# Conditioned convolution and gated feed-forward layer using seven-product block matrix products

A Trainium2 kernel in Tile, and a series of changes to it. Each change is traced through the code, then its result is given.

The kernel runs the phases `in`, `out`, `gu` and `down`, each a block matrix product made of the seven products P1 to P7 over halves of tokens, depth and outputs. Most operands are split into a rounded F32R part, copied by ScalarE, and a remainder, subtracted by VectorE; TensorE multiplies into PSUM banks, and sums of squares give the normalisation factors. Work is emitted slot by slot: `schedule` ties a step to a slot, and `later` and `run` delay a step by a number of slots in `waiting`. Each engine keeps its program order, and data dependencies between engines follow the order of emission. Buffers rotate by tag, with 17 `big` slots, 10 `tmp` slots and 8 PSUM banks.

## The inputs

The reference program's inputs, by name, type and shape:

~~~text
x: float32 [1, 2048, 1024]
c: float32 [1, 1024]
ada_w: float32 [1, 1024, 6144]
ada_b: float32 [1, 6144]
norm_gains: float32 [1, 4, 1024]
conv_w_in: float32 [1, 1024, 3072]
conv_w: float32 [1, 3, 1024]
conv_w_out: float32 [1, 1024, 1024]
attn_w_qkv: float32 [0, 1024, 3072]
attn_rel_bias: float32 [0, 16, 513]
attn_w_out: float32 [0, 1024, 1024]
ffn_w_gate_up: float32 [1, 1024, 5632]
ffn_w_down: float32 [1, 2816, 1024]
~~~

## The kernel

This version passes the check below. Parts that the changes do not touch are left out, as marked.

~~~python
from contextlib import ExitStack
from functools import partial
import numpy as np
import concourse.bass as bass
import concourse.tile as tile
from concourse import mybir
from concourse._compat import with_exitstack
F32 = mybir.dt.float32
F32R = mybir.dt.float32r
AF = mybir.ActivationFunctionType
ALU = mybir.AluOpType
P = 128
D = 1024
T = 2048
FF = 2816
KD = D // P
NF = FF // P
FH = NF // 2
EPS = 1e-6
CH = 512
NU = 2
KQ = FH // 2
QW = KQ * 2 * P
PARTS = ((0, 512), (512, 1024), (1024, QW))
LEAD = 3
UNSPLIT = {"P5": "c"}
EARLY = 5
WHOLE, BLOCKS, SUMS, HIGH, LOW = 5, 9, 7, 5, 4
X_LOAD, X_HIGH, X_LOW = 6, 4, 3
GU1_EARLY = 0
INNER_AT = (8, 74, 89, 104, 119, 162, 186)
INNER_EVERY = (9, 5, 5, 5, 5, 8, 8)
NBIG, NWP, NRAW, NTMP, NRB = 17, 7, 16, 10, 2
VB, VG, VW, VC = 0, 48, 80, 104
FEATURES = {"P1": "A11", "P2": "A12", "P3": "S4", "P4": "A22", "P5": "S1", "P6": "S2", "P7": "S3"}
LEAD_TURN = ("P1", "P2", "P7", "P6", "P5", "P3", "P4")
STEP_TURN = ("P1", "P2", "P6", "P5", "P3", "P7", "P4")
OUTER_TURN = ("P1", "P6", "P7", "P4", "P5", "P2", "P3")
INNER_TURN = ("P1", "P7", "P6", "P4", "P5", "P2", "P3")
EARLY_TURN = ("P1", "P2", "P6", "P7", "P5", "P4", "P3")
FIRST_OF = {"P1": "11", "P7": "22", "P6": "21", "P3": "12"}
SECOND_OF = {"P2": "11", "P5": "22", "P4": "21"}
LAST_OF = {"P2": "11", "P5": "22", "P4": "21", "P3": "12"}
PLAIN = {"P2": 0, "P3": 0, "P7": 1, "P4": 1}
RAW_BLOCK = {"P1": 0, "P2": 3, "P3": 2}
# ... lines 46 to 62 left out
):
    nc = tc.nc
    class Engine:
        def __init__(self, engine):
            self.engine = engine
        def __getattr__(self, op):
            f = getattr(self.engine, op)
            def emit(*args, **kwargs):
                return tc.keep_in_program_order(f(*args, **kwargs))
            return emit
    V, A, PE, G, SP = map(Engine, (nc.vector, nc.scalar, nc.tensor, nc.gpsimd, nc.sync))
    const = ctx.enter_context(tc.tile_pool(name="const", bufs=1))
    bigs, pairs, raws, sb = (ctx.enter_context(tc.tile_pool(name=n, bufs=1)) for n in ("bigs", "pairs", "raws", "sb"))
    dram = ctx.enter_context(tc.tile_pool(name="dram", bufs=1, space=bass.MemoryType.DRAM))
    ps = ctx.enter_context(tc.tile_pool(name="ps", bufs=1, space=bass.MemoryType.PSUM))
    def big(name, dt=F32):
        return bigs.tile([P, 4, CH], dt, tag="big", bufs=NBIG, name=name)
    def raw(name):
        return raws.tile([P, CH], F32, tag="raw", bufs=NRAW, name=name)
    def pair(name):
        return pairs.tile([P, 2, CH], F32, tag="wp", bufs=NWP, name=name)
    def tmp(name):
        return sb.tile([P, CH + 2], F32, tag="tmp", bufs=NTMP, name=name)
    def small(n, name):
        return sb.tile([P, n], F32, tag="small", bufs=16, name=name)
    def bank(name):
        return ps.tile([P, CH], F32, tag="mm", bufs=8, name=name)
    now = [0]
    waiting = []
    def later(slots, f):
        waiting.append((now[0] + slots, len(waiting), f))
    def run(gen):
        def step():
            n = next(gen, None)
            if n is not None:
                later(n, step)
        step()
    def due():
        while True:
            ready = [w for w in waiting if w[0] <= now[0]]
            if not ready:
                return
# ... lines 105 to 107 left out
    def spare_bank():
        s = slots[min(int(now[0]), len(slots) - 1)]
        return s.ph.kind in ("in", "gu") or s.op not in ("P1", "P2")
    vt = const.tile([P, 112 + 24], F32, name="vt")[:, :112]
    A.dma_start(vt, vec)
    ident = const.tile([P, P], F32, name="ident")
# ... lines 114 to 117 left out
    one = const.tile([P, P], F32, name="one")
    V.memset(one, 1.0)
    mean = const.tile([P, 1], F32, name="mean")
    V.memset(mean, 1.0 / D)
    mhalf = const.tile([P, 4], F32, name="mhalf")
    V.memset(mhalf, -0.5)
    carry = const.tile([P, KD, 2], F32, name="carry")
    V.memset(carry, 0.0)
    cact = const.tile([P, KD], F32, name="cact")
    A.activation(cact, vt[:, VC : VC + KD], AF.Silu)
    mA = [const.tile([P, KD], F32, name=f"mA{i}") for i in range(2)]
    mB = [const.tile([P, KD], F32, name=f"mB{i}") for i in range(2)]
    mG = [const.tile([P, KD], F32, name=f"mG{i}") for i in range(2)]
    def col(t, k):
        return t[:, k : k + 1]
    def columns(row, r, n=4):
        A.copy(r[0:1, : n * P], row[0:1, : n * P])
        for c in range(n):
            PE.transpose(row[:, c : c + 1], r[0:1, c * P : (c + 1) * P], ident[0:1, 0:1])
    def mods_later(ms, pace):
        s2 = {(m, h): sb.tile([P, KD], F32, tag="ms", bufs=4, name=f"ms{m}_{h}") for m in ms for h in range(2)}
        for h in range(2):
            half = slice(h * CH, (h + 1) * CH)
            row = raw(f"c{ms[0]}_{h}")
            SP.dma_start(row, c_row[:, half].to_broadcast((P, CH)))
            todo = [(m, n) for m in ms for n in range(KD)]
            tiles = {}
            def load(i, half=half, todo=todo, tiles=tiles):
                if i < len(todo):
                    m, n = todo[i]
                    tiles[i] = raw(f"ada{m}_{half.start}_{n}")
                    SP.dma_start(tiles[i], ada[m - 1, n][:, half])
            load(0)
            yield pace
            load(1)
            yield pace
            A.activation(row, row, AF.Silu)
            load(2)
            yield pace
            for i, (m, n) in enumerate(todo):
                load(i + 3)
                t = tiles.pop(i)
                V.tensor_tensor_reduce(t, t, row, 1.0, 0.0, ALU.mult, ALU.add, col(s2[m, h], n))
                yield pace
        for m in ms:
            i, which = m // 3, m % 3
            t = small(KD, f"mf{m}")
            V.tensor_tensor(t, s2[m, 0], s2[m, 1], ALU.add)
            b = vt[:, VB + m * KD : VB + (m + 1) * KD]
            if which == 0:
                V.tensor_tensor(mB[i], t, b, ALU.add)
            else:
                V.tensor_tensor(t, t, b, ALU.add)
                g = VG + (2 * i + which - 1) * KD
                if which == 1:
                    V.scalar_tensor_tensor(mA[i], t, 1.0, vt[:, g : g + KD], ALU.add, ALU.mult)
                else:
                    V.tensor_tensor(mG[i], t, vt[:, g : g + KD], ALU.mult)
            yield 1
    def root(v, name):
        q = sb.tile([P, 4], F32, tag="q", bufs=8, name=name + "q")
        G.tensor_tensor(q, v, mhalf, ALU.pow)
        yield 1
        return q
    def at_once(gen):
        while True:
            try:
                next(gen)
            except StopIteration as e:
                return e.value
    def diagonal(q, name):
        dg = tmp(name + "d")
        for t in range(4):
            V.tensor_scalar(dg[:, t * P : (t + 1) * P], ident, q[:, t : t + 1], None, ALU.mult)
        return dg
    def spread(dg, name):
        ps_ = bank(name + "b")
        PE.matmul(ps_, one, dg[:, :CH], start=True, stop=True)
        rb = sb.tile([P, CH], F32, tag="rb", bufs=NRB, name=name + "r")
        A.copy(rb, ps_)
        return rb
    def spread_later(q, name, put, lag=4):
        dg = diagonal(q, name)
        yield lag
        put(spread(dg, name))
    def keep_row(q, name, lag=8, E=A):
        row = scratch([CH], name + "w")
        later(lag, lambda: E.dma_start(row.rearrange("(p t) -> p t", t=4), q))
        return row
    def repeat_later(row, name, put, lag=8):
        rb = sb.tile([P, CH], F32, tag="rb", bufs=NRB, name=name + "r")
        SP.dma_start(rb, row.rearrange("(a n) -> a n", a=1).to_broadcast((P, CH)))
        yield lag
        put(rb)
    def norm_of_sums(acc, name):
        st = bank(name + "s")
        for t in range(4):
            PE.matmul(st[:, t : t + 1], acc[:, t * P : (t + 1) * P], mean, start=True, stop=True)
        v = small(4, name + "v")
        V.tensor_scalar(v, st[:, :4], EPS, None, ALU.add)
        yield 1
        return (yield from root(v, name))
    def norm_of_rows(g, name, put):
        s = [small(4, f"{name}a{i}") for i in range(2)]
        rows = [(t, i) for t in range(4) for i in range(2)]
        xr = {}
        def load(k):
            if k < len(rows):
                t, i = rows[k]
                xr[k] = raw(f"xr{g}{t}{i}")
                r0 = g * CH + t * P
                SP.dma_start(xr[k], x[r0 : r0 + P, i * CH : (i + 1) * CH])
# ... lines 230 to 243 left out
    def scratch(shape, name):
        return dram.tile(shape, F32, name=name)
# ... lines 246 to 253 left out
    def width(kind, grp):
        return CH
# ... lines 256 to 260 left out
    class Blocks:
        NEEDS = {"P1": ("11",), "P2": ("21",), "P7": ("12", "22"), "P6": ("12", "22", "11+")}
        AFTER = {"P5": ("P2", "P6")}
        FROM = {"11": 0, "12": 1, "22": 2, "21": 3, "11+": 0}
        def __init__(self, kind, grp):
            self.kind, self.grp, self.b, self.split, self.summed = kind, grp, {}, {}, set()
        def load(self, op):
            for i in self.NEEDS.get(op, ()):
                if i not in self.b:
                    self.b[i] = load_block(self.kind, self.grp, self.FROM[i])
# ... lines 271 to 280 left out
        def operand(self, op):
            return self.b[{"P1": "11", "P2": "21", "P3": "22", "P4": "21", "P5": "11+", "P6": "11+", "P7": "12"}[op]]
    class Between(Blocks):
        TURN = ("P1", "P3", "P5", "P2", "P7", "P6", "P4")
        NEEDS = {"P1": ("11",), "P3": ("22",), "P5": ("12",), "P2": ("21",)}
        AFTER = {"P5": ("P1",), "P6": ("P5",), "P4": ("P2",)}
# ... lines 287 to 296 left out
        def operand(self, op):
            return self.b[{"P1": "11", "P3": "22", "P5": "11", "P2": "21", "P7": "12", "P6": "11", "P4": "21"}[op]]
    class Single:
        AFTER = {}
        def __init__(self, kind, grp, cols):
            self.kind, self.grp, self.cols = kind, grp, cols
        def load(self, op):
            self.t = raw(f"{self.kind}{self.grp}{op}")[:, : self.cols.stop - self.cols.start]
            if op in ("P1", "P2", "P3"):
                src = weights[self.kind][self.grp, {"P1": 0, "P2": 3, "P3": 2}[op]]
            else:
                src = kept[self.kind, self.grp, op]
            SP.dma_start(self.t, src[:, self.cols])
        def sum(self, op):
            pass
        def operand(self, op):
            return self.t
# ... lines 314 to 365 left out
    def all_inner_sums(op, first, every, pace, E):
        for o in ("P5", "P7", "P6", "P4"):
            inner_w[op, o] = scratch([P, QW], f"qdown{op}{o}")
        for n, (c0, c1) in enumerate(PARTS):
            schedule(first + n * every, lambda c0=c0, c1=c1: run(inner_sums(op, c0, c1, pace, E)))
        schedule(first + len(PARTS) * every - 1, lambda: run(inner_rest(op, E)))
    def feature_sums(o, m, pace, lag, E):
        def load(u, k):
            t = raw(f"x{o}{u}{k}")
            SP.dma_start(t, act_d[u][o][:, k, :])
            return t
        def store(i, t):
            A.dma_start(inner_d[o][i][:, m, :], t)
        x21, x22 = load(1, m), load(1, KQ + m)
        yield pace
        x11 = load(0, m)
        yield pace
        E.tensor_tensor(x22, x21, x22, ALU.add)
        later(lag, partial(store, "S1", x22))
        x12 = load(0, KQ + m)
        yield pace
        E.tensor_tensor(x21, x11, x21, ALU.subtract)
        later(lag, partial(store, "S3", x21))
        yield pace
        E.tensor_tensor(x11, x22, x11, ALU.subtract)
        later(lag, partial(store, "S2", x11))
        yield pace
        E.tensor_tensor(x12, x12, x11, ALU.subtract)
        later(lag, partial(store, "S4", x12))
    class Piece:
        AFTER = {}
        def __init__(self, op, i, part):
            self.op, self.i, self.part, self.split = op, i, part, {}
            self.n = 4 * P if part < 2 or i in PLAIN else 2 * P
        def load(self, _):
            op, i = self.op, self.i
            c0, c1 = PARTS[self.part]
            src = outer_w[op][RAW_BLOCK[i]] if i in RAW_BLOCK else inner_w[op, i]
            self.t = raw(f"down{op}{i}")
            SP.dma_start(self.t[:, : c1 - c0], src[:, c0:c1])
            if self.n > c1 - c0:
                rest = rest_w[op] if i == "P4" else outer_w[op][4][:, : 2 * P] if i == "P2" else outer_w[op][4][:, 2 * P :]
                SP.dma_start(self.t[:, c1 - c0 : self.n], rest)
        def sum(self, op):
            pass
        def operand(self, op):
            return self.t[:, : self.n]
    class Weight:
        def __init__(self, kind, grp, op, of, keep=False, ks=None, whole_words=False):
            self.whole_words = whole_words
            self.kind, self.grp, self.op, self.of, self.keep = kind, grp, op, of, keep
# ... lines 417 to 427 left out
        def blocks(self):
            if self.of:
                self.of.load(self.op)
        def sums(self):
            if self.of:
                for op in self.of.AFTER.get(self.op, ()):
                    advance("low", self.of.split[op].place)
                self.of.sum(self.op)
        def high(self):
            if self.of:
                self.t = self.of.operand(self.op)
                if self.whole_words:
                    return
                self.w = pair(f"{self.kind}{self.grp}{self.op}")
                A.copy(self.w[:, 0, : self.n].bitcast(F32R), self.t)
        def low(self):
            if self.of and not self.whole_words:
                w, n = self.w, self.n
                V.tensor_tensor(w[:, 1, :n].bitcast(F32R), self.t, w[:, 0, :n], ALU.subtract)
                if self.keep:
                    kept[self.key] = scratch([P, 2, CH], f"k{self.kind}{self.grp}{self.op}")
                    E, lag = (SP, 1) if self.kind == "gu" else (A, 2)
                    later(lag, lambda: E.dma_start(kept[self.key][:, :, :n], w[:, :, :n]))
# ... lines 451 to 494 left out
    def lockstep(ph):
        turn = [("P1", 0), ("P2", 0), ("P1", 1), ("P2", 1)] + [(op, 0) for op in STEP_TURN[2:]]
        return [Slot(ph, n, op, sub) for op, sub in turn for n in range(4)]
    def nested(ph):
        return [Step(ph, op, i, part) for op in OUTER_TURN
                for i in (EARLY_TURN if op == OUTER_TURN[0] else INNER_TURN) for part in range(len(PARTS))]
    class Group:
# ... lines 502 to 521 left out
        def after(self, op):
# ... lines 523 to 540 left out
            if op in ("P5", "P7") and {"P5", "P7"} <= self.done:
                V.tensor_tensor(self.c22, self.pd, self.c22, ALU.add)
                self.ready("22")
        def ready(self, c):
            self.done.add(c)
            getattr(self, "ready_" + self.what)(c)
# ... lines 547 to 559 left out
        def ready_C(self, c):
            self.ready_c(c, 4)
# ... lines 562 to 567 left out
            def rest():
                V.scalar_tensor_tensor(t, u[:, 1 : CH + 1], w(1), t, ALU.mult, ALU.add)
                V.scalar_tensor_tensor(t, u[:, 0:CH], w(0), t, ALU.mult, ALU.add)
# ... lines 571 to 608 left out
        def last_g(self):
            ph, k = self.ph, self.i % FH
            V.tensor_tensor(self.act(1), self.c21, self.c22, ALU.mult)
            if self.i >= FH:
                place = k if k == FH - 1 else k // 2 + KQ * (k % 2)
                later(1, partial(store_operands, act_d[ph.u], place, ("A11", ph.y[k][:, 0, :]), ("A12", ph.y[k][:, 2, :])))
                run(sums(ph.y[k], act_d[ph.u], place, f"{self.name}s"))
        def ready_z(self, c):
            ph = self.ph
            tok, n = {"11": (0, self.i), "12": (0, self.i + 4), "21": (1, self.i), "22": (1, self.i + 4)}[c]
            z = ph.z(tok, n)
            if c == "12":
                A.copy(z, self.pa)
            ph.tiles_done[tok] += 1
            add_square(ph.acc, tok, z, f"{ph.name}q{tok}{n}")
            ph.tile_ready(tok, n, z)
            if ph.tiles_done[tok] == KD:
                ph.half_ready(tok)
    def add_square(acc, key, z, name, E=V, lag=1, in_turn=True):
        def square(t):
            if in_turn:
                A.activation(t[:, :CH].rearrange("p (t n) -> p n t", t=4), z.rearrange("p (n t) -> p n t", t=4), AF.Square)
            else:
                A.activation(t[:, :CH], z, AF.Square)
        if key not in acc:
            acc[key] = tmp(name)
            square(acc[key])
        else:
            sq = tmp(name)
            square(sq)
            later(lag, lambda: E.tensor_tensor(acc[key][:, :CH], acc[key][:, :CH], sq[:, :CH], ALU.add))
    def store_operands(d, k, *os):
        for o, src in os:
            SP.dma_start(d[o][:, k, :], src)
    stay = [{} for _ in range(NU)]
    def sums(t, d, k, name, own=None):
        s1, s2, s4 = (tmp(f"{name}{i}")[:, :CH] for i in (1, 2, 4))
        store = partial(store_operands, d, k)
        yield 1
# ... lines 648 to 667 left out
        store(("S4", s4))
    def high(t, kn, name):
        hi = big(name + "h", F32R)
        A.copy(hi[:, :kn, :], t[:, :kn, :])
        return hi
    def low(t, hi, kn, name=None):
        lo = big(name + "l", F32R) if name else t.bitcast(F32R)
        V.tensor_tensor(lo[:, :kn, :], t[:, :kn, :], hi[:, :kn, :].bitcast(F32), ALU.subtract)
        return hi, lo
    def scaled(t, i, kk, rb, k4):
        V.scalar_tensor_tensor(t[:, k4, :], t[:, k4, :], col(mA[i], kk * 4 + k4), rb, ALU.mult, ALU.mult)
    def shifted(t, i, kk, k4):
        A.activation(t[:, k4, :], t[:, k4, :], AF.Identity, bias=col(mB[i], kk * 4 + k4))
    class Features:
        def __init__(self, ph, src, rb, i):
            self.ph, self.src, self.rb, self.i, self.t, self.hi = ph, src, rb, i, {}, {}
            self.place = {"a": (0, 0), "b": (0, 1), "c": (1, 0), "d": (1, 1)}
        def load(self, *keys):
            for key in keys:
                self.t[key] = big(f"{self.ph.name}{key}")
                self.src(self.t[key], *self.place[key])
        def scale(self, key, k4s=range(4)):
            tok, kk = self.place[key]
            for k4 in k4s:
                scaled(self.t[key], self.i, kk, self.rb[tok], k4)
        def shift(self, key, k4s=range(4)):
            for k4 in k4s:
                shifted(self.t[key], self.i, self.place[key][1], k4)
        def s1(self):
            V.tensor_tensor(self.t["c"], self.t["c"], self.t["d"], ALU.add)
        def s4(self):
            V.tensor_tensor(self.t["b"], self.t["b"], self.t["a"], ALU.subtract)
        SOURCE = {"A11": "a", "A12": "b", "S3": "e", "S2": "a", "S1": "c", "S4": "b", "A22": "d"}
        def high(self, op):
            self.hi[op] = high(self.t[self.SOURCE[op]], 4, self.ph.name + op)
        def low(self, op):
            self.ph.A[op, 0] = low(self.t[self.SOURCE[op]], self.hi[op], 4, self.ph.name + op)
        def upper(self, op, shift=False, less=None, k4s=range(4)):
            t, name = self.t[self.SOURCE[op]], self.ph.name + op
            if k4s[0] == 0:
                self.ph.A[op, 0] = big(name + "h", F32R), big(name + "l", F32R)
            A_ = self.ph.A[op, 0]
            for k4 in k4s:
                if shift:
                    self.shift(self.SOURCE[op], (k4,))
                if less:
                    a, b = (self.t[x] for x in less)
                    V.tensor_tensor(t[:, k4, :], a[:, k4, :], b[:, k4, :], ALU.subtract)
                A.copy(A_[0][:, k4, :], t[:, k4, :])
        def s3(self):
            self.t["e"] = big(f"{self.ph.name}e")
            self.upper("S3", less=("a", "c"))
        def lower(self, op, k4s):
            t, (hi, lo) = self.t[self.SOURCE[op]], self.ph.A[op, 0]
            for k4 in k4s:
                V.tensor_tensor(lo[:, k4, :], t[:, k4, :], hi[:, k4, :].bitcast(F32), ALU.subtract)
    def normalized(f, at, early):
        for op, off, step in (
            ("P1", -12, partial(f.load, "a")), ("P1", -9, partial(f.scale, "a")),
            ("P1", -7, partial(f.upper, "A11", True, k4s=(0, 1))), ("P1", -6, partial(f.lower, "A11", (0, 1))),
            ("P1", -6, partial(f.upper, "A11", True, k4s=(2, 3))), ("P1", -5, partial(f.lower, "A11", (2, 3))),
            ("P2", -11, partial(f.load, "b")), ("P2", -9, partial(f.scale, "b", (0, 1))),
            ("P2", -8, partial(f.scale, "b", (2, 3))),
            ("P2", -7, partial(f.upper, "A12", True)), ("P2", -6, partial(f.lower, "A12", (0, 1))),
            ("P2", -5, partial(f.lower, "A12", (2, 3))),
            ("P7", -11, partial(f.load, "c")), ("P7", -8, partial(f.scale, "c")), ("P7", -7, partial(f.shift, "c")),
            ("P7", -6, f.s3), ("P7", -5, partial(f.lower, "S3", (0, 1))), ("P7", -4, partial(f.lower, "S3", (2, 3))),
            ("P6", -12, partial(f.load, "d")), ("P6", -7, partial(f.scale, "d")), ("P6", -6, partial(f.shift, "d")),
            ("P6", -5, f.s1), ("P6", -4, partial(f.upper, "S2", less=("c", "a"))),
            ("P6", -4, partial(f.lower, "S2", (0, 1))), ("P6", -3, partial(f.lower, "S2", (2, 3))),
            ("P5", -6, partial(f.high, "S1")), ("P5", -5, partial(f.low, "S1")),
            ("P3", -8, f.s4), ("P3", -5, partial(f.high, "S4")), ("P3", -4, partial(f.low, "S4")),
            ("P4", -7, partial(f.high, "A22")), ("P4", -6, partial(f.low, "A22")),
        ):
            at(op, off - early, step)
    def loaded(ph, slots, first):
        d = y_d[ph.u]
        tiles = {}
        for n, s in enumerate(slots):
            if s.n == 0:
                op = FEATURES[s.op]
                k0 = 0
                k = slice(s.ks[0], s.ks[-1] + 1)
                name = f"{ph.name}{op}{s.key}"
                if (op, s.key) not in tiles:
                    tiles[op, s.key] = {}
                def load(op=op, k0=k0, k=k, t=tiles[op, s.key], name=name):
                    if not t:
                        t[0] = big(name)
                    SP.dma_start(t[0][:, k, :], d[op][:, k0 + k.start : k0 + k.stop, :])
                def upper(k=k, t=tiles[op, s.key], name=name):
                    if len(t) < 2:
                        t[1] = big(name + "h", F32R)
                    A.copy(t[1][:, k, :], t[0][:, k, :])
                def lower(op=op, key=s.key, k=k, t=tiles[op, s.key]):
                    lo = t[0].bitcast(F32R)
                    V.tensor_tensor(lo[:, k, :], t[0][:, k, :], t[1][:, k, :].bitcast(F32), ALU.subtract)
                    ph.A[op, key] = t[1], lo
                if op in ("A11", "A12", "S1", "S2"):
                    if s.sub == 0:
                        def last(t=tiles[op, s.key], name=name):
                            if not t:
                                t.update({0: big(name), 1: big(name + "h", F32R)})
                            return [x[:, KD // 2 - 1, :] for x in (t[1], t[0].bitcast(F32R))]
                        def upper_of(src, last=last):
                            A.copy(last()[0], src)
                        def lower_of(src, last=last):
                            hi, lo = last()
                            V.tensor_tensor(lo, src, hi.bitcast(F32), ALU.subtract)
# ... lines 777 to 786 left out
    def streamed(ph, steps, first):
# ... lines 788 to 795 left out
        for j in range(0, len(tiles), 4):
# ... lines 797 to 800 left out
            def load(four=four, t=t, j=j):
                t[0] = big(f"down0x{j}")
                x = 0
                while x < len(four):
                    _, op, i, k = four[x]
                    m = sum(four[y][1:3] == (op, i) for y in range(x, len(four)))
                    o = FEATURES[op]
                    if i in ("P1", "P2", "P4"):
                        src = act_d[i == "P4"][o][:, (0 if i == "P1" else KQ) + k :][:, :m, :]
                    else:
                        src = inner_d[o][FEATURES[i]][:, k : k + m, :]
                    SP.dma_start(t[0][:, x : x + m, :], src)
                    x += m
            def upper(t=t, m=len(four), j=j):
                t[1] = big(f"down0x{j}h", F32R)
                A.copy(t[1][:, :m, :], t[0][:, :m, :])
            def lower(t=t, m=len(four)):
                t[2] = t[0].bitcast(F32R)
                V.tensor_tensor(t[2][:, :m, :], t[0][:, :m, :], t[1][:, :m, :].bitcast(F32), ALU.subtract)
            n = four[0][0]
            sums = any(op == "P1" and i in ("P5", "P6", "P7") and k == KQ - 1 for _, op, i, k in four)
            ready = 2 if sums else -X_LOAD
            schedule(first + max(n - X_LOAD, ready), load)
            schedule(first + max(n - X_HIGH, ready + 1), upper)
            schedule(first + max(n - X_LOW, ready + 2), lower)
    def rest(ph, op, u, at):
        t = {}
        ph.at[op, "rest", u] = t, 0
        wide = lambda x: x.rearrange("p (a n) -> p a n", a=1)
        def load():
            t[0] = wide(raw(f"down0r{op}{u}"))
            SP.dma_start(t[0], act_d[u][FEATURES[op]][:, FH - 1 :, :])
        def upper():
            t[1] = wide(raw(f"down0r{op}{u}h")).bitcast(F32R)
            A.copy(t[1], t[0])
        def lower():
            t[2] = t[0].bitcast(F32R)
            V.tensor_tensor(t[2], t[0], t[1].bitcast(F32), ALU.subtract)
        schedule(at - 6, load)
        schedule(at - 4, upper)
        schedule(at - 3, lower)
    phases = [Phase(k, u) for k, u in (("in", 0), ("out", 0), ("in", 1), ("out", 1),
                                       ("gu", 0), ("gu", 1), ("down", 0))]
# ... lines 844 to 855 left out
    def schedule(slot, f):
        events.setdefault(max(slot, 0), []).append(f)
# ... lines 858 to 890 left out
    BEFORE = {"low": "high", "high": "sums", "sums": "blocks"}
# ... lines 892 to 898 left out
    def supply(i):
        for step, (_, ahead) in steps.items():
            advance(step, position[i + ahead])
    rb1 = {}
    def put(d, key, rb):
        d[key] = rb
    def after_out(ph, tok):
# ... lines 906 to 914 left out
        def load(k):
            z, xt = raw(f"zz{u}{tok}{k}"), raw(f"xx{u}{tok}{k}")
            SP.dma_start(z, z_d[u][tok][:, k, :])
            SP.dma_start(xt, xt_d[u * 2 + tok, k // 4][:, (k % 4) * CH : (k % 4 + 1) * CH])
            tiles[k] = z, xt
# ... lines 920 to 923 left out
        for k in range(KD):
            if k + 2 < KD:
                load(k + 2)
            z, xt = tiles.pop(k)
            V.scalar_tensor_tensor(z, z, col(mG[0], k), rb[0], ALU.mult, ALU.mult)
            V.tensor_tensor(xt, xt, z, ALU.add)
            later(2, partial(add_square, acc, 0, xt, f"nq{u}{tok}{k}"))
            later(3, partial(A.dma_start, x1_d[u][tok][:, k, :], xt))
            yield 2
        yield 7
        q = yield from norm_of_sums(acc[0], f"m{u}{tok}")
        rb1[u, tok] = keep_row(q, f"m{u}{tok}")
    def after_down(ph, u, tok):
        rb = {}
        if (u, tok) == LAST:
            yield 1
            yield from last_half(ph)
            return
        xt = {}
        def load(k):
            if tok:
                xt[k] = tmp(f"down0xo{u}{tok}{k}")[:, :CH]
                SP.dma_start(xt[k], x1_d[u][tok][:, k, :])
            elif k % 4 == 0:
                t = big(f"down0xo{u}{tok}{k}")
                SP.dma_start(t, x1_d[u][tok][:, k : k + 4, :])
                xt.update({k + i: t[:, i, :] for i in range(4)})
        def tile(k, lag):
            z = ph.z(u, tok, k)
            V.tensor_tensor(z, z, rb[0], ALU.mult)
            V.tensor_tensor(xt[k], xt[k], z, ALU.add)
            later(lag, partial(A.dma_start, out_tile(u, tok, k), xt[k]))
        if not tok:
            load(0)
            load(4)
            yield 4.5
            q = at_once(norm_of_sums(ph.acc[u, tok], f"o{u}{tok}"))
            yield 1
            dg = diagonal(q, f"o{u}{tok}")
            yield 1
            rb[0] = spread(dg, f"o{u}{tok}")
            ph.tiles = [partial(tile, k, 0.5) for k in range(KD)]
            return
        yield 6
        q = yield from norm_of_sums(ph.acc[u, tok], f"o{u}{tok}")
        yield from spread_later(q, f"o{u}{tok}", partial(put, rb, 0), 3)
        if not u:
            yield 7
        load(0)
        load(1)
        yield 2
        for k in range(KD):
            if k + 2 < KD:
                load(k + 2)
            tile(k, 2.5)
            yield 1.5
    LAST = (0, 0)
    def out_tile(u, tok, k):
        return out[u * 2 + tok, k // 4][:, (k % 4) * CH : (k % 4 + 1) * CH]
    ON_PE, ON_POOL, LAST_TURN = (0, 1, 2, 3), (5, 6), (4, 0, 5, 1, 2, 6, 3, 7)
    def sums_of_squares(ph, sq, first):
        for t in range(4):
            PE.matmul(col(ph.st, t + 4 * first), sq[:, t * P : (t + 1) * P], mean, start=True, stop=True)
    def all_but_one(ph):
        ph.st = bank("lasts")
        sums_of_squares(ph, ph.acc[LAST], True)
    def last_half(ph):
        u, tok = LAST
        sums = {}
        def fill():
            if ph.tiles:
                ph.tiles.pop(0)()
        def add_x(k):
            sums[k] = bank(f"lastx{k}")
            PE.matmul(sums[k], ident, ph.xt[k], start=True, stop=False, skip_group_check=True)
        v = small(4, "lastv")
        V.tensor_scalar(v, ph.st[:, 4:8], EPS, None, ALU.add)
        for k in ON_PE[:2]:
            add_x(k)
        sums_of_squares(ph, ph.sq, False)
        for k in ON_PE[2:]:
            add_x(k)
        fill()
        V.tensor_tensor(v, v, ph.st[:, :4], ALU.add)
        steps = root(v, "last")
        next(steps)
        fill()
        q = at_once(steps)
        dg = tmp("lastd")
        b, warm = bank("lastb"), bank("lastw")
        for t in range(4):
            c = slice(t * P, (t + 1) * P)
            V.tensor_scalar(dg[:, c], ident, q[:, t : t + 1], None, ALU.mult)
            PE.matmul(b[:, c], one, dg[:, c], start=True, stop=True)
        for _ in range(2):
            PE.matmul(warm, one, dg[:, :CH], start=True, stop=True)
        for k in LAST_TURN:
            z, xt = ph.z(u, tok, k), ph.xt[k]
            V.tensor_tensor(z, z, b, ALU.mult)
            if k in ON_PE:
                PE.matmul(sums[k], ident, z, start=False, stop=True, skip_group_check=True)
                A.copy(xt, sums[k])
                A.dma_start(out_tile(u, tok, k), xt)
            else:
                (G if k in ON_POOL else V).tensor_tensor(xt, xt, z, ALU.add)
                SP.dma_start(out_tile(u, tok, k), xt)
        while ph.tiles:
            fill()
        yield
    def before_last(ph):
        ph.xt = {}
        for k in range(KD):
            ph.xt[k] = raw(f"xl{k}")
            SP.dma_start(ph.xt[k], x1_d[LAST[0]][LAST[1]][:, k, :])
    def inner_products(ph):
        ph.tiles_done = {(u, tok): 0 for u in range(NU) for tok in range(2)}
        ph.sum, ph.bank, parts = {}, {}, {}
        def tile_of(name, u, n):
            if (name, u) not in ph.sum:
                ph.sum[name, u] = big(f"down0z{name}{u}")
            return ph.sum[name, u][:, n, :]
        def four(u, tok, h):
            return ph.sum[{(0, 0): "C11", (0, 1): "C12", (1, 0): "C21", (1, 1): "C22"}[tok, h], u]
        def z(u, tok, k):
            return four(u, tok, k // 4)[:, k % 4, :]
        def done(u, tok, k):
            t = z(u, tok, k)
            ph.tiles_done[u, tok] += 1
            n = ph.tiles_done[u, tok]
            scaled_z = partial(A.activation, t, t, AF.Copy, scale=col(mG[1], k))
            if (u, tok) == LAST and n == KD:
                ph.sq = tmp("lastq")
                A.activation(ph.sq[:, :CH], t, AF.Square)
                scaled_z()
            else:
                late = not tok and n >= KD - 2
                later(0 if late else 1, partial(add_square, ph.acc, (u, tok), t, f"down0q{u}{tok}{k}",
                                               V, 1 if tok else 0.5, False))
                later(1 if late else 2, scaled_z)
                if (u, tok) == LAST and n == KD - 1:
                    later(1.5, partial(all_but_one, ph))
            if n == KD:
                run(after_down(ph, u, tok))
        def evict(op, i, g):
            t = ph.bank[op, i][g]
            c = FIRST_OF.get(i) or SECOND_OF[i]
            u, n = int(c[0]) - 1, g + 2 * (int(c[1]) - 1)
            to, base = {"P1": ("C11", None), "P6": ("C12", "C11"), "P7": ("C22", "C12"), "P4": ("C21", "C22"),
                        "P5": ("C12", "C12"), "P2": ("C11", "C11"), "P3": ("C12", "C12")}[op]
            dst = tile_of(to, u, n)
            if op == "P5" and u:
# ... lines 1075 to 1090 left out
            if LAST_OF.get(i) == c and op in ("P2", "P3", "P5", "P4"):
                tok, up = {"P2": (0, 0), "P3": (0, 1), "P5": (1, 1), "P4": (1, 0)}[op]
                done(u, tok, n + 4 * up)
        def product(s, only=None):
            op, i = s.op, s.i
            kind = {"P2": "pb", "P7": "pd", "P4": "pd"}.get(i, "pa")
# ... lines 1097 to 1121 left out
        def z(tok, n, ph=ph):
            if (tok, n // 4) not in ph.zt:
                ph.zt[tok, n // 4] = big(f"{ph.name}z{tok}{n // 4}")
            return ph.zt[tok, n // 4][:, n % 4, :]
        def tile_ready(tok, n, zt, ph=ph):
            later(1, partial(SP.dma_start, z_d[ph.u][tok][:, n, :], zt))
        def half_ready(tok, ph=ph):
            run(after_out(ph, tok))
        ph.z, ph.tile_ready, ph.half_ready = z, tile_ready, half_ready
    def from_xt(u):
        return lambda t, tok, kk: SP.dma_start(t, xt_d[u * 2 + tok, kk].rearrange("p (a b) -> p a b", a=4))
    def start():
# ... lines 1134 to 1136 left out
        s2 = [sb.tile([P, KD], F32, tag="ms", bufs=4, name=f"ms1_{h}") for h in range(2)]
# ... lines 1138 to 1153 left out
        def squares(tok, rs):
            if tok not in sq:
                sq[tok] = small(4, f"a{tok}")
            for r in rs:
                t = pair_of(xr[tok][r // 2], r % 2)
                A.activation(t, t, AF.Square, scale=1.0 / 32.0, accum_out=col(sq[tok], r))
        def factor(tok, meanwhile=lambda: None):
            v = small(4, f"v{tok}")
            V.tensor_scalar(v, sq[tok], EPS, None, ALU.add)
# ... lines 1163 to 1171 left out
        def turned(q):
            columns(rows[q], mods[0, q][:, 0, :], 2)
# ... lines 1174 to 1177 left out
        def fold(q):
# ... lines 1179 to 1183 left out
            V.tensor_tensor(mB[0][:, n], rows[q][:, :2], vt[:, VB + n.start : VB + n.stop], ALU.add)
        def mult(key, k4):
            t = f.t[key][:, k4, :]
            V.tensor_tensor(t, t, rb[f.place[key][0]], ALU.mult)
        def shift(key, k4):
            t, k = f.t[key][:, k4, :], f.place[key][1] * 4 + k4
            A.activation(t, t, AF.Identity, bias=col(mB[0], k), scale=col(mA[0], k))
        def upper(op, k4):
            if (op, 0) not in ph.A:
                ph.A[op, 0] = big(f"{ph.name}{op}h", F32R), big(f"{ph.name}{op}l", F32R)
            A.copy(ph.A[op, 0][0][:, k4, :], f.t[f.SOURCE[op]][:, k4, :])
        def lower(op, k4):
            hi, lo = ph.A[op, 0]
            V.tensor_tensor(lo[:, k4, :], f.t[f.SOURCE[op]][:, k4, :], hi[:, k4, :].bitcast(F32), ALU.subtract)
# ... lines 1198 to 1201 left out
        def follow(first, ns=range(3)):
            for n in ns:
                slots[first + n].g.after(slots[first + n].op)
        def passed(i):
            now[0] = i
            due()
# ... lines 1208 to 1235 left out
        def warm(n):
            for _ in range(n):
                PE.matmul(b, one, w, start=True, stop=True)
# ... lines 1239 to 1332 left out
        def e(k):
            V.tensor_tensor(f.t["e"][:, k, :], f.t["a"][:, k, :], f.t["c"][:, k, :], ALU.subtract)
            upper("S3", k)
# ... lines 1336 to 1378 left out
    for ph in phases[1:]:
# ... lines 1380 to 1384 left out
        for i, s in enumerate(slots):
            if s.ph is ph and s.n == 0 and s.op not in turn:
                turn[s.op] = i
        def at(op, off, fn, turn=turn):
            schedule(turn[op] + off, fn)
        if ph.kind == "in":
            rb_in = {}
            for tok in range(2):
                g = ph.u * 2 + tok
                schedule(f - 69 + 26 * tok, lambda g=g, tok=tok: run(norm_of_rows(g, f"r{g}", partial(put, rb_in, tok))))
            normalized(Features(ph, from_xt(ph.u), rb_in, 0), at, 0)
        else:
            rb = {}
            src = lambda t, tok, kk, u=ph.u: SP.dma_start(t, x1_d[u][tok][:, kk * 4 : kk * 4 + 4, :])
            for tok, op in ((0, "P1"), (1, "P7")):
                go = lambda u=ph.u, tok=tok, rb=rb: run(repeat_later(rb1[u, tok], f"h{u}{tok}", partial(put, rb, tok)))
                at(op, -18 - 2 * ph.u, go)
            normalized(Features(ph, src, rb, 1), at, GU1_EARLY * ph.u)
    schedule(24, lambda: run(sums_later("out", range(4), 2)))
    gu0, gu1, down = (first[n] for n in ("gu0", "gu1", "down0"))
    schedule(gu0 + 4, lambda: run(outer_sums(0.95, V)))
    for n, op in enumerate(OUTER_TURN):
        all_inner_sums(op, gu0 + INNER_AT[n], INNER_EVERY[n], 1.25, V)
    for m in range(KQ):
        for n, op in enumerate(OUTER_TURN):
            at = (28 * (m + 1) + 10 + 4 * n, 1.0, 3) if m < KQ - 1 else (149 + 14 * n, 1.0, 3) if n else (149, 0.7, 1.5)
            schedule(gu1 + at[0], lambda op=op, m=m, at=at: run(feature_sums(FEATURES[op], m, *at[1:], V)))
    schedule(first["out0"] - 2, lambda: run(mods_later((3,), 1.25)))
    schedule(first["out0"] - 23, lambda: run(mods_later((2,), 1.0)))
    schedule(first["in1"] + 60, lambda: run(mods_later((4,), 1.25)))
    schedule(gu1 + 4, lambda: run(mods_later((5,), 1.25)))
    schedule(len(slots) - 2, lambda: before_last(phases[-1]))
    def multiply(s, ks=None, follow=True):
        g, op = s.g, s.op
        ks = ks or s.ks
        if s.first and op in ("P1", "P2", "P7") and ks[0] == 0:
            t = bank(f"{s.ph.name}{op}_{s.n}")
            setattr(g, {"P1": "pa", "P2": "pb", "P7": "pd"}[op], t)
        acc = {"P2": "pb", "P7": "pd", "P4": "pd"}.get(op, "pa")
        acc = getattr(g, acc)
        if s.w.whole_words:
            for k in ks:
                PE.matmul(acc, s.w.t[:, k * P : (k + 1) * P], s.ph.whole[op][:, k, :], start=False,
                          stop=k == s.ks[-1], skip_group_check=True)
            if follow:
                g.after(op)
# ... lines 1431 to 1443 left out
    for i, s in enumerate(slots):
# ... lines 1445 to 1460 left out
        due()
    while waiting:
        now[0] += 1
        due()
def kernel(x, c, ada_w, ada_b, norm_gains, conv_w_in, conv_w, conv_w_out,
# ... lines 1466 to 1479 left out
    QUADS = ((0, 0), (0, 1), (1, 1), (1, 0))
# ... lines 1481 to 1507 left out
    args = [nc.dram_tensor(n, a.shape, F32, kind="ExternalInput").ap() for n, a in arrays.items()]
    args.append(nc.dram_tensor("out_d", (T // CH, 2, P, 4 * CH), F32, kind="ExternalOutput").ap())
# ... lines 1510 to 1515 left out
~~~

## The check

Each version is built for the chip and then run in the instruction-level simulator with its race detector on. The run must end, and the outputs must be finite and agree with the reference within bounds. A version can fail by a data race (a PSUM bank conflict among them), a semaphore race, a deadlock, NaN or inf, wrong values, a read of memory that it has not written, or a refusal by the build. The simulator fills memory that was never written with NaN and refuses most reads of bytes that still belong to an earlier tile. Tile gives a tile its slot at its first write; tiles of one tag take their slots in the order in which the code first writes them, while other ready work may be reordered; a deadlock over slots is found when the kernel is built.

## Change 1, to the kernel above

This one passes the check and is taken as given; some later changes start from it.

~~~diff
--- before.py
+++ after.py
@@ -702,12 +702,10 @@
             self.hi[op] = high(self.t[self.SOURCE[op]], 4, self.ph.name + op)
         def low(self, op):
             self.ph.A[op, 0] = low(self.t[self.SOURCE[op]], self.hi[op], 4, self.ph.name + op)
-        def upper(self, op, shift=False, less=None, k4s=range(4)):
+        def upper(self, op, shift=False, less=None):
             t, name = self.t[self.SOURCE[op]], self.ph.name + op
-            if k4s[0] == 0:
-                self.ph.A[op, 0] = big(name + "h", F32R), big(name + "l", F32R)
-            A_ = self.ph.A[op, 0]
-            for k4 in k4s:
+            A_ = self.ph.A[op, 0] = big(name + "h", F32R), big(name + "l", F32R)
+            for k4 in range(4):
                 if shift:
                     self.shift(self.SOURCE[op], (k4,))
                 if less:
@@ -724,8 +722,8 @@
     def normalized(f, at, early):
         for op, off, step in (
             ("P1", -12, partial(f.load, "a")), ("P1", -9, partial(f.scale, "a")),
-            ("P1", -7, partial(f.upper, "A11", True, k4s=(0, 1))), ("P1", -6, partial(f.lower, "A11", (0, 1))),
-            ("P1", -6, partial(f.upper, "A11", True, k4s=(2, 3))), ("P1", -5, partial(f.lower, "A11", (2, 3))),
+            ("P1", -8, partial(f.upper, "A11", True)), ("P1", -7, partial(f.lower, "A11", (0, 1))),
+            ("P1", -6, partial(f.lower, "A11", (2, 3))),
             ("P2", -11, partial(f.load, "b")), ("P2", -9, partial(f.scale, "b", (0, 1))),
             ("P2", -8, partial(f.scale, "b", (2, 3))),
             ("P2", -7, partial(f.upper, "A12", True)), ("P2", -6, partial(f.lower, "A12", (0, 1))),
@@ -736,7 +734,7 @@
             ("P6", -5, f.s1), ("P6", -4, partial(f.upper, "S2", less=("c", "a"))),
             ("P6", -4, partial(f.lower, "S2", (0, 1))), ("P6", -3, partial(f.lower, "S2", (2, 3))),
             ("P5", -6, partial(f.high, "S1")), ("P5", -5, partial(f.low, "S1")),
-            ("P3", -8, f.s4), ("P3", -5, partial(f.high, "S4")), ("P3", -4, partial(f.low, "S4")),
+            ("P3", -8, f.s4), ("P3", -6, partial(f.high, "S4")), ("P3", -5, partial(f.low, "S4")),
             ("P4", -7, partial(f.high, "A22")), ("P4", -6, partial(f.low, "A22")),
         ):
             at(op, off - early, step)
@@ -939,6 +937,9 @@
             yield 1
             yield from last_half(ph)
             return
+        yield 6 if tok else 2
+        q = yield from norm_of_sums(ph.acc[u, tok], f"o{u}{tok}")
+        yield from spread_later(q, f"o{u}{tok}", partial(put, rb, 0), 3 if tok else 1)
         xt = {}
         def load(k):
             if tok:
@@ -948,26 +949,7 @@
                 t = big(f"down0xo{u}{tok}{k}")
                 SP.dma_start(t, x1_d[u][tok][:, k : k + 4, :])
                 xt.update({k + i: t[:, i, :] for i in range(4)})
-        def tile(k, lag):
-            z = ph.z(u, tok, k)
-            V.tensor_tensor(z, z, rb[0], ALU.mult)
-            V.tensor_tensor(xt[k], xt[k], z, ALU.add)
-            later(lag, partial(A.dma_start, out_tile(u, tok, k), xt[k]))
-        if not tok:
-            load(0)
-            load(4)
-            yield 4.5
-            q = at_once(norm_of_sums(ph.acc[u, tok], f"o{u}{tok}"))
-            yield 1
-            dg = diagonal(q, f"o{u}{tok}")
-            yield 1
-            rb[0] = spread(dg, f"o{u}{tok}")
-            ph.tiles = [partial(tile, k, 0.5) for k in range(KD)]
-            return
-        yield 6
-        q = yield from norm_of_sums(ph.acc[u, tok], f"o{u}{tok}")
-        yield from spread_later(q, f"o{u}{tok}", partial(put, rb, 0), 3)
-        if not u:
+        if tok and not u:
             yield 7
         load(0)
         load(1)
@@ -975,8 +957,11 @@
         for k in range(KD):
             if k + 2 < KD:
                 load(k + 2)
-            tile(k, 2.5)
-            yield 1.5
+            z = ph.z(u, tok, k)
+            V.tensor_tensor(z, z, rb[0], ALU.mult)
+            V.tensor_tensor(xt[k], xt[k], z, ALU.add)
+            later(2.5 if tok else 0.5, partial(A.dma_start, out_tile(u, tok, k), xt[k]))
+            yield 1.5 if tok else 0.25
     LAST = (0, 0)
     def out_tile(u, tok, k):
         return out[u * 2 + tok, k // 4][:, (k % 4) * CH : (k % 4 + 1) * CH]
@@ -990,9 +975,6 @@
     def last_half(ph):
         u, tok = LAST
         sums = {}
-        def fill():
-            if ph.tiles:
-                ph.tiles.pop(0)()
         def add_x(k):
             sums[k] = bank(f"lastx{k}")
             PE.matmul(sums[k], ident, ph.xt[k], start=True, stop=False, skip_group_check=True)
@@ -1003,12 +985,8 @@
         sums_of_squares(ph, ph.sq, False)
         for k in ON_PE[2:]:
             add_x(k)
-        fill()
         V.tensor_tensor(v, v, ph.st[:, :4], ALU.add)
-        steps = root(v, "last")
-        next(steps)
-        fill()
-        q = at_once(steps)
+        q = at_once(root(v, "last"))
         dg = tmp("lastd")
         b, warm = bank("lastb"), bank("lastw")
         for t in range(4):
@@ -1027,8 +1005,6 @@
             else:
                 (G if k in ON_POOL else V).tensor_tensor(xt, xt, z, ALU.add)
                 SP.dma_start(out_tile(u, tok, k), xt)
-        while ph.tiles:
-            fill()
         yield
     def before_last(ph):
         ph.xt = {}
@@ -1056,7 +1032,7 @@
                 A.activation(ph.sq[:, :CH], t, AF.Square)
                 scaled_z()
             else:
-                late = not tok and n >= KD - 2
+                late = (u, tok) == LAST and n >= KD - 2
                 later(0 if late else 1, partial(add_square, ph.acc, (u, tok), t, f"down0q{u}{tok}{k}",
                                                V, 1 if tok else 0.5, False))
                 later(1 if late else 2, scaled_z)
@@ -1407,7 +1383,7 @@
         all_inner_sums(op, gu0 + INNER_AT[n], INNER_EVERY[n], 1.25, V)
     for m in range(KQ):
         for n, op in enumerate(OUTER_TURN):
-            at = (28 * (m + 1) + 10 + 4 * n, 1.0, 3) if m < KQ - 1 else (149 + 14 * n, 1.0, 3) if n else (149, 0.7, 1.5)
+            at = (28 * (m + 1) + 10 + 4 * n, 1.0, 3) if m < KQ - 1 else (149 + 10 * n, 1.0, 3) if n else (149, 0.7, 1.5)
             schedule(gu1 + at[0], lambda op=op, m=m, at=at: run(feature_sums(FEATURES[op], m, *at[1:], V)))
     schedule(first["out0"] - 2, lambda: run(mods_later((3,), 1.25)))
     schedule(first["out0"] - 23, lambda: run(mods_later((2,), 1.0)))
~~~

## Change 2, on top of change 1

~~~diff
--- before.py
+++ after.py
@@ -624,7 +624,7 @@
             ph.tile_ready(tok, n, z)
             if ph.tiles_done[tok] == KD:
                 ph.half_ready(tok)
-    def add_square(acc, key, z, name, E=V, lag=1, in_turn=True):
+    def add_square(acc, key, z, name, E=G, lag=1, in_turn=True):
         def square(t):
             if in_turn:
                 A.activation(t[:, :CH].rearrange("p (t n) -> p n t", t=4), z.rearrange("p (n t) -> p n t", t=4), AF.Square)
@@ -702,10 +702,12 @@
             self.hi[op] = high(self.t[self.SOURCE[op]], 4, self.ph.name + op)
         def low(self, op):
             self.ph.A[op, 0] = low(self.t[self.SOURCE[op]], self.hi[op], 4, self.ph.name + op)
-        def upper(self, op, shift=False, less=None):
+        def upper(self, op, shift=False, less=None, k4s=range(4)):
             t, name = self.t[self.SOURCE[op]], self.ph.name + op
-            A_ = self.ph.A[op, 0] = big(name + "h", F32R), big(name + "l", F32R)
-            for k4 in range(4):
+            if k4s[0] == 0:
+                self.ph.A[op, 0] = big(name + "h", F32R), big(name + "l", F32R)
+            A_ = self.ph.A[op, 0]
+            for k4 in k4s:
                 if shift:
                     self.shift(self.SOURCE[op], (k4,))
                 if less:
~~~

The change makes GpSimd the default engine of the addition in `add_square`, and gives `upper` a `k4s` argument that defaults to all four blocks. Two things are to be checked: whether `upper` allocates `ph.A[op, 0]` once and fills all its blocks for every call in `normalized` and `s3`, and whether the additions on `G` precede the reads of `acc` and release their `tmp` slots without a cycle.

In the version it starts from, `normalized` calls `f.upper` for A11, A12 and S2, and `s3` calls `self.upper("S3", less=("a", "c"))`. None of the four passes `k4s`, so `k4s[0] == 0` is true, and each call makes one pair of `big` tiles and walks blocks 0 to 3. The copies and their order are unchanged.

The default `E` is used in `ready_z` and `after_out`; `done` passes V. Both operands are `tmp` tiles in SBUF, so the Trainium skill's GPSIMD page, which denies that engine PSUM, does not stand against them. The addition is still emitted by `later(lag, ...)` one slot after its Square, so only its engine changes. In `after_out` the last addition comes 3 slots after the last pass begins, and `norm_of_sums` comes at 2 + 7 = 9.

ScalarE first writes `sq`, and the addition reads it last. Squares in that loop stand 2 slots apart, so `acc` and one `sq` hold 2 of 10 slots. The order of emission, and with it every first write and last read of a `tmp` tile, is that of the version it starts from; Square, addition, matmul and `pow` each wait on work emitted earlier, so their releases close no circle.

Verdict: it passes the check.

Result: the version passed the check.

## Change 3, to the kernel above

This one passes the check and is taken as given; a later change starts from it.

~~~diff
--- before.py
+++ after.py
@@ -724,8 +724,8 @@
     def normalized(f, at, early):
         for op, off, step in (
             ("P1", -12, partial(f.load, "a")), ("P1", -9, partial(f.scale, "a")),
-            ("P1", -7, partial(f.upper, "A11", True, k4s=(0, 1))), ("P1", -6, partial(f.lower, "A11", (0, 1))),
-            ("P1", -6, partial(f.upper, "A11", True, k4s=(2, 3))), ("P1", -5, partial(f.lower, "A11", (2, 3))),
+            ("P1", -8, partial(f.upper, "A11", True)), ("P1", -7, partial(f.lower, "A11", (0, 1))),
+            ("P1", -6, partial(f.lower, "A11", (2, 3))),
             ("P2", -11, partial(f.load, "b")), ("P2", -9, partial(f.scale, "b", (0, 1))),
             ("P2", -8, partial(f.scale, "b", (2, 3))),
             ("P2", -7, partial(f.upper, "A12", True)), ("P2", -6, partial(f.lower, "A12", (0, 1))),
@@ -736,7 +736,7 @@
             ("P6", -5, f.s1), ("P6", -4, partial(f.upper, "S2", less=("c", "a"))),
             ("P6", -4, partial(f.lower, "S2", (0, 1))), ("P6", -3, partial(f.lower, "S2", (2, 3))),
             ("P5", -6, partial(f.high, "S1")), ("P5", -5, partial(f.low, "S1")),
-            ("P3", -8, f.s4), ("P3", -5, partial(f.high, "S4")), ("P3", -4, partial(f.low, "S4")),
+            ("P3", -8, f.s4), ("P3", -6, partial(f.high, "S4")), ("P3", -5, partial(f.low, "S4")),
             ("P4", -7, partial(f.high, "A22")), ("P4", -6, partial(f.low, "A22")),
         ):
             at(op, off - early, step)
@@ -819,7 +819,7 @@
                 V.tensor_tensor(t[2][:, :m, :], t[0][:, :m, :], t[1][:, :m, :].bitcast(F32), ALU.subtract)
             n = four[0][0]
             sums = any(op == "P1" and i in ("P5", "P6", "P7") and k == KQ - 1 for _, op, i, k in four)
-            ready = 2 if sums else -X_LOAD
+            ready = 4 if sums else -X_LOAD
             schedule(first + max(n - X_LOAD, ready), load)
             schedule(first + max(n - X_HIGH, ready + 1), upper)
             schedule(first + max(n - X_LOW, ready + 2), lower)
~~~

## Change 4, on top of change 3

~~~diff
--- before.py
+++ after.py
@@ -724,8 +724,8 @@
     def normalized(f, at, early):
         for op, off, step in (
             ("P1", -12, partial(f.load, "a")), ("P1", -9, partial(f.scale, "a")),
-            ("P1", -8, partial(f.upper, "A11", True)), ("P1", -7, partial(f.lower, "A11", (0, 1))),
-            ("P1", -6, partial(f.lower, "A11", (2, 3))),
+            ("P1", -7, partial(f.upper, "A11", True, k4s=(0, 1))), ("P1", -6, partial(f.lower, "A11", (0, 1))),
+            ("P1", -6, partial(f.upper, "A11", True, k4s=(2, 3))), ("P1", -5, partial(f.lower, "A11", (2, 3))),
             ("P2", -11, partial(f.load, "b")), ("P2", -9, partial(f.scale, "b", (0, 1))),
             ("P2", -8, partial(f.scale, "b", (2, 3))),
             ("P2", -7, partial(f.upper, "A12", True)), ("P2", -6, partial(f.lower, "A12", (0, 1))),
~~~

The change splits the writing of A11 in `normalized` into two `upper` calls over blocks (0, 1) and (2, 3), each followed by its `lower`, the first starting one slot later. Two things are to be checked: whether both halves of `ph.A["A11", 0]` are fully written before the P1 matmuls read them, and whether the resulting first-write order of `big` tiles lets every slot be released in time.

`upper` makes a pair of tiles only when `k4s[0] == 0`, so the call at P1 - 7 with (0, 1) makes `ph.A["A11", 0]`, and the call at P1 - 6 with (2, 3) uses the same pair. Blocks 0 and 1 of the low tile follow at P1 - 6, blocks 2 and 3 at P1 - 5. `early` is 0 in both callers, since `GU1_EARLY` is 0. All eight blocks are emitted by P1 - 5, 5 slots before the first P1 step. Tile "a" is fully shifted at P1 - 6; `s3` reads it at P7 - 6, and P7 stands after P1 in `LEAD_TURN` and `STEP_TURN`. At least three products stand between P1 and P3 there, so `s4`, at P3 - 8, also comes after the shift.

The first write of the high tile moves from P1 - 8 to P1 - 7, and that of the low tile from P1 - 7 to P1 - 6. Their last readers, the P1 matmuls, do not move, nor does `s4`, which reads "a" last. At every point of emission the held `big` tiles are those of the version it starts from or fewer, so no first write among the 17 slots needs an additional release.

Verdict: it passes the check.

Result: the version passed the check.

## Change 5, on top of change 1

~~~diff
--- before.py
+++ after.py
@@ -624,7 +624,7 @@
             ph.tile_ready(tok, n, z)
             if ph.tiles_done[tok] == KD:
                 ph.half_ready(tok)
-    def add_square(acc, key, z, name, E=V, lag=1, in_turn=True):
+    def add_square(acc, key, z, name, E=G, lag=1, in_turn=True):
         def square(t):
             if in_turn:
                 A.activation(t[:, :CH].rearrange("p (t n) -> p n t", t=4), z.rearrange("p (n t) -> p n t", t=4), AF.Square)
@@ -949,7 +949,26 @@
                 t = big(f"down0xo{u}{tok}{k}")
                 SP.dma_start(t, x1_d[u][tok][:, k : k + 4, :])
                 xt.update({k + i: t[:, i, :] for i in range(4)})
-        if tok and not u:
+        def tile(k, lag):
+            z = ph.z(u, tok, k)
+            V.tensor_tensor(z, z, rb[0], ALU.mult)
+            V.tensor_tensor(xt[k], xt[k], z, ALU.add)
+            later(lag, partial(A.dma_start, out_tile(u, tok, k), xt[k]))
+        if not tok:
+            load(0)
+            load(4)
+            yield 4.5
+            q = at_once(norm_of_sums(ph.acc[u, tok], f"o{u}{tok}"))
+            yield 1
+            dg = diagonal(q, f"o{u}{tok}")
+            yield 1
+            rb[0] = spread(dg, f"o{u}{tok}")
+            ph.tiles = [partial(tile, k, 0.5) for k in range(KD)]
+            return
+        yield 6
+        q = yield from norm_of_sums(ph.acc[u, tok], f"o{u}{tok}")
+        yield from spread_later(q, f"o{u}{tok}", partial(put, rb, 0), 3)
+        if not u:
             yield 7
         load(0)
         load(1)
~~~

The change defaults `add_square` to GpSimd and inserts into `after_down` a `tile` function, a branch for a `tok` of 0 that fills `ph.tiles` and returns, and a second `norm_of_sums` and spread. Two things are to be checked: whether the repeated normalisation reads a complete `ph.acc` and leaves the right `rb[0]`, and whether every `out_tile(1, 0, k)` is written by a call that runs.

A `tok` of 1 now goes through `norm_of_sums` and `spread_later` twice. With its eighth tile at slot t, the last addition is emitted at t + 2 and first read at t + 6. Nothing alters `ph.acc` between the passes, so the second leaves the same factor in `rb[0]`. For (1, 0) the addition at t + 1.5 precedes the read at t + 2, and the read after `yield 4.5` meets the same sum. The new default engine does not touch these additions, since `done` passes V.

With a `tok` of 0 the generator enters `if not tok:`, sets `ph.tiles = [partial(tile, k, 0.5) for k in range(KD)]` and returns. The loop below, which stores `out_tile(u, tok, k)`, is never reached for (1, 0). Its eight stores exist only inside those partials. In the version it starts from, `last_half` has no `fill` and does not name `ph.tiles`; its own stores go to `LAST`, which is (0, 0).

So the eight partials are never called. Eight [128, 512] pieces of the output, tokens 1024 to 1535, are never written and keep the simulator's NaN; a chip would leave them unwritten as well.

Verdict: it produces NaN or inf.

Result: the version produced NaN or inf.

~~~text
output 0 (1, 2048, 1024): relative error nan (under 2e-2 is asked for); farthest at (0, 1024, 0): nan for 1.6520931720733643; 524288 of 2097152 elements are not finite
~~~
